# A change to a kernel

A Trainium2 kernel in Tile. Each change is traced through the code before it is run; then its result is given, and at the end why.

## The inputs

From the reference program:

~~~python
D_MODEL = 1024
BATCH = 1
SEQ = 256
DEPTH = 4
DEC_BATCH = 1
DEC_SEQ = 64
PAST_LEN = 512
CHUNK = 64
N_META = 16
N_MIXERS = 4
EXPAND = 2
E_WIDTH = EXPAND * D_MODEL
EPS = 1e-6
A_HEADS = 16
A_DK = E_WIDTH // A_HEADS
A_DV = E_WIDTH // A_HEADS
A_BLOCK = 16
B_WIDTH = E_WIDTH
B_BLOCKS = 8
B_BS = B_WIDTH // B_BLOCKS
B_CONV = 4
B_C = 8.0
C_HEADS = 16
C_NOPE = 128
C_ROPE = 64
C_V = E_WIDTH // C_HEADS
C_Q_LORA = 512
C_KV_LORA = 256
C_SCALE = (C_NOPE + C_ROPE) ** -0.5
ROPE_BASE = 10000.0
Q_BLOCK = 128
PAD_CHUNK = 2 ** 30
D_WIDTH = E_WIDTH
D_CONV = 31
NL_A = (DEPTH + 3) // 4
NL_B = (DEPTH + 2) // 4
NL_C = (DEPTH + 1) // 4
NL_D = DEPTH // 4
kernel_name = "hybrid_streaming_encoder_step"
F32 = jnp.float32
~~~

The reference program's inputs, by name, type and shape:

~~~text
x_prompt: float32 [1, 256, 1024]
x_sample: float32 [1, 64, 1024]
state_hgrn: float32 [1, 1, 16, 128, 128]
state_rglru_h: float32 [1, 1, 2048]
state_rglru_conv: float32 [1, 1, 3, 2048]
cache_mla_latent: float32 [1, 1, 528, 256]
cache_mla_rope: float32 [1, 1, 528, 64]
state_conformer_conv: float32 [1, 1, 30, 2048]
meta_tokens: float32 [16, 1024]
norm_pre: float32 [4, 1024]
norm_post: float32 [4, 1024]
a_w_in: float32 [1, 1024, 8192]
a_lb_logits: float32 [2, 2048]
a_norm_g: float32 [1, 128]
a_w_out: float32 [1, 2048, 1024]
b_w_in: float32 [1, 1024, 4096]
b_conv_w: float32 [1, 4, 2048]
b_conv_b: float32 [1, 2048]
b_wa: float32 [1, 8, 256, 256]
b_ba: float32 [1, 2048]
b_wx: float32 [1, 8, 256, 256]
b_bx: float32 [1, 2048]
b_lambda: float32 [1, 2048]
b_w_out: float32 [1, 2048, 1024]
c_w_in: float32 [1, 1024, 2880]
c_q_norm: float32 [1, 512]
c_kv_norm: float32 [1, 256]
c_w_uq: float32 [1, 512, 3072]
c_w_uk: float32 [1, 256, 2048]
c_w_uv: float32 [1, 256, 2048]
c_w_out: float32 [1, 2048, 1024]
d_w_in: float32 [1, 1024, 6144]
d_conv_w: float32 [1, 31, 2048]
d_conv_b: float32 [1, 2048]
d_ln_g: float32 [1, 2048]
d_ln_b: float32 [1, 2048]
d_w_out: float32 [1, 2048, 1024]
~~~

## The kernel

This version passes the check below. Parts that the changes do not touch are left out, as marked.

~~~python
import math
from contextlib import ExitStack
import numpy as np
import concourse.bacc as bacc
import concourse.bass as bass
import concourse.tile as tile
from concourse import mybir
F32 = mybir.dt.float32
F32R = mybir.dt.float32r
I32 = mybir.dt.int32
AF = mybir.ActivationFunctionType
OP = mybir.AluOpType
AX = mybir.AxisListType.X
PSUM = bass.MemoryType.PSUM
D = 1024
E = 2048
NS = 64
NP = 272
NT = NS + NP
NMETA = 16
NCACHE = 528
KD = D // 128
KE = E // 128
EPS = 1e-6
C_SCALE = 192.0 ** -0.5
DTAP = 31
PE_TAPS = 8
POOL_TAPS = 6
LN_SET = "natural_log_exp_and_others"
MPAR = {"a": 2, "b": 4, "c": 2, "d": 4}
VEC = {}
_n = 0
for _name, _w in (("npre", 32), ("npost", 32), ("lb0", 16), ("lb1", 16), ("ang", 1), ("bcw", 64), ("bcb", 16),
                  ("ba", 16), ("bx", 16), ("lam", 16), ("h0", 16), ("cqn", 4), ("ckn", 2), ("dcw", DTAP * 16),
                  ("dcb", 16), ("dlg", 16), ("dlb", 16), ("m0", 1), ("m1", 1)):
    VEC[_name] = (_n, _w)
    _n += _w
NVEC = _n
def out_groups(layer):
    mp = MPAR[layer]
    kg = 1024 // (128 * mp)
    return [(layer + "o1", i, 1024) for i in range(KE // kg)] + [(layer + "o2", m, 1024) for m in range(2 * mp, 16)]
def layer_groups(layer):
# ... lines 44 to 47 left out
    elif layer == "b":
        for n in range(8):
# ... lines 50 to 52 left out
            if n < 6:
                g += [("bg", 2 * n, 1024), ("bg", 2 * n + 1, 1024)]
        g += [("bg", j, 1024) for j in (12, 13, 14)] + [("bw", 7, 1024), ("bg", 15, 1024)]
    elif layer == "c":
        g += [("cq", i, 1024) for i in range(4)] + [("ck", i, 1024) for i in range(2)] + [("cp", 0, 1024)]
        ng = iter(range(16))
        cg = lambda n=1: [("cg", next(ng), 1024) for _ in range(n)]
        g += cg(4)
        g += [("cun", 0, 1024), ("cup", 0, 512), ("cuk", 0, 1024), ("cuv", 0, 1024)]
        for p in range(8):
            g += cg()
            g += [("cun", p + 1, 1024), ("cup", p + 1, 512)] if p < 7 else cg()
            if p % 2 and p < 7:
                g += [("cuk", (p + 1) // 2, 1024), ("cuv", (p + 1) // 2, 1024)]
            elif p in (0, 2, 4):
                g += cg()
    else:
        for j in range(16):
            g += [("db", j, 1024), ("da", j, 1024)]
            if 3 <= j < 13:
                g += [("dg", j - 3, 1024)]
        g += [("dg", j, 1024) for j in range(10, 16)]
    return g + out_groups(layer)
def all_groups(layers):
    return [x for l in layers for x in layer_groups(l)]
def _kxm(w, c0, n):
    k = w.shape[0] // 128
    return w[:, c0:c0 + n].reshape(k, 128, n).transpose(1, 0, 2)
# ... lines 81 to 108 left out
def _cols(a):
    a = np.asarray(a)
    n, c = a.shape
    return a.reshape(n, c // 128, 128).transpose(2, 0, 1).reshape(128, -1)
# ... lines 113 to 161 left out
OUTS = {"y": (128, KD, NT), "hg": (2, 128, 16, 128), "rh": (128, 2, 16), "rc": (128, 2, 16, 3), "lat": (128, 2, NT),
# ... lines 163 to 176 left out
class Weights:
    STAGE, SPLIT = 3, 5
    def __init__(self, tc, ctx, dram, groups):
        self.nc = tc.nc
        self.groups = groups
        self.off = np.cumsum([0] + [128 * n for _, _, n in groups])
        self.dram = dram
        self.stage = ctx.enter_context(tc.tile_pool(name="wstage", bufs=self.STAGE))
        self.split = ctx.enter_context(tc.tile_pool(name="wsplit", bufs=self.SPLIT))
        self.raw, self.parts = {}, {}
        self.nd = self.ns = self.cur = 0
    def dma(self, limit):
        while self.nd < min(limit, len(self.groups)):
            i = self.nd
            n = self.groups[i][2]
            t = self.stage.tile([128, 1024], F32, name="wraw")
            self.nc.sync.dma_start(t[:, :n], self.dram[int(self.off[i]):int(self.off[i + 1])].rearrange("(p n) -> p n", p=128))
            self.raw[i] = t
            self.nd += 1
    def tick(self):
        self.step()
        if self.ns - self.cur < 2:
            self.step()
    def step(self, lead=SPLIT - 2):
        i = self.ns
        if i < len(self.groups) and i <= self.cur + lead:
            self.dma(i + 1)
            n = self.groups[i][2]
            hi = self.split.tile([128, 1024], F32R, name="whi")
            lo = self.split.tile([128, 1024], F32R, name="wlo")
# ... lines 207 to 213 left out
    def second(self, i):
        if i in self.raw:
            hi, lo = self.parts[i]
            n = self.groups[i][2]
            self.nc.vector.tensor_tensor(lo[:, :n], self.raw.pop(i)[:, :n], hi[:, :n].bitcast(F32), op=OP.subtract)
    def get(self, name, idx):
        i = self.cur
        assert self.groups[i][:2] == (name, idx), (self.groups[i], name, idx)
        while self.ns <= i:
            self.step()
        self.second(i)
        self.cur += 1
        return self.parts.pop(i)
class Trunk:
    def __init__(self, tc, ctx, d, layers):
        self.tc, self.ctx, self.d, self.layers = tc, ctx, d, layers
        nc = self.nc = tc.nc
        self.V, self.A, self.G, self.PE = nc.vector, nc.scalar, nc.gpsimd, nc.tensor
        c = self.const = ctx.enter_context(tc.tile_pool(name="const", bufs=1))
        self.x = c.tile([128, KD, NT], F32, name="x")
        self.vec = c.tile([128, NVEC], F32, name="vec")
        self.ident = c.tile([128, 128], F32, name="ident")
        self.ones = c.tile([128, 128], F32, name="ones")
        self.eps = c.tile([128, 1], F32, name="eps")
        self.uh = c.tile([128, KD, NT], F32R, name="uh")
        self.ul = c.tile([128, KD, NT], F32R, name="ul")
        self.nrm = ctx.enter_context(tc.tile_pool(name="nrm", bufs=2))
        self.w = Weights(tc, ctx, d["wts"], all_groups(layers))
    def start(self):
        nc = self.nc
        for k in range(KD):
            nc.sync.dma_start(self.x[:, k], self.d["x0"][:, k])
        self.w.dma(Weights.STAGE)
        nc.scalar.dma_start(self.vec[:, :64], self.d["vec"][:, :64])
        nc.scalar.dma_start(self.vec[:, 64:], self.d["vec"][:, 64:])
        nc.scalar.dma_start(self.ident, self.d["k_ident"])
        self.V.memset(self.ones, 1.0)
        self.V.memset(self.eps, EPS)
    def col(self, name, i=0, n=1):
        o, _ = VEC[name]
        return self.vec[:, o + i:o + i + n]
    def pool(self, st, name, bufs, space=None):
        kw = {} if space is None else {"space": space}
        return st.enter_context(self.tc.tile_pool(name=name, bufs=bufs, reuse_waits="tile", **kw))
    def mm(self, out, l, r, start=True, stop=True):
        self.PE.matmul(out, l, r, start=start, stop=stop)
    def mm3(self, out, wh, wl, xh, xl, start, stop):
        self.mm(out, wh, xh, start, False)
        self.mm(out, wh, xl, False, False)
        self.mm(out, wl, xh, False, stop)
    def in_tile(self, name, idx):
        if self.early:
            self.w.tick()
            return self.early.pop((name, idx))
        if self.head is not None:
            self.open_psum()
        wh, wl = self.w.get(name, idx)
        out = self.acc()
        h = wh.rearrange("p (k c) -> p k c", k=KD)
        l = wl.rearrange("p (k c) -> p k c", k=KD)
        for k in range(KD):
            self.mm3(out[:, :NT], h[:, k], l[:, k], self.uh[:, k], self.ul[:, k], k == 0, k == KD - 1)
        self.w.tick()
        return out[:, :NT]
    def split(self, hi, lo, src):
        self.A.activation(hi, src, AF.Copy)
        self.V.tensor_tensor(lo, src, hi.bitcast(F32), op=OP.subtract)
    def rstd(self, ss, n, pool=None, name="rstd"):
        l = self.nrm.tile([128, NT], F32, name="lnss", bufs=1)
        r = (pool or self.nrm).tile([128, NT], F32, name=name)
        self.A.activation(l, ss, AF.Ln, scale=1.0 / n, bias=self.eps)
        self.A.activation(r, l, AF.Exp, scale=-0.5)
        return r
    def og_alloc(self, pool):
        self.oh = pool.tile([128, KE, NT], F32R, name="oh")
        self.ol = pool.tile([128, KE, NT], F32R, name="ol")
    def first_norm(self):
# ... lines 291 to 293 left out
        ss = hp.tile([128, 512], F32, name="hss")
        nc.scalar.preload_act_table_set(LN_SET)
        for k in range(KD):
            sq = self.nrm.tile([128, NT], F32, name="sq")
# ... lines 298 to 305 left out
    def first_tiles(self, i, r, upd):
        names = [g[:2] for g in layer_groups("abcd"[i])[:4]]
        hp = self.pool(self.head, "head4", 1, PSUM)
        accs = [hp.tile([128, 512], F32, name=f"hacc{j}") for j in range(4)]
# ... lines 310 to 312 left out
        for k in range(KD):
            u = self.nrm.tile([128, NT], F32, name="u32")
# ... lines 315 to 324 left out
        self.early = {n: a[:, :NT] for n, a in zip(names, accs)}
    def open_psum(self):
        assert not self.early
        self.head.close()
        self.head = None
        self.psum = ExitStack()
        self.psum_pools(self.psum)
    def outproj(self, i, layer, ready, close):
        nc, mp = self.nc, MPAR[layer]
        V, A, G = self.V, self.A, self.G
# ... lines 335 to 350 left out
        with ExitStack() as st:
            bp = self.pool(st, "bnd", 1)
            yg = bp.tile([128, KD, NT], F32, name="yg")
            sums = {n: bp.tile([128, NT], F32, name="sum" + n) for n in ("s" if last else "spqx")}
            tail = {}
            def add(n, m, t):
                if m == 7:
                    tail[n] = t
                elif m:
                    V.tensor_tensor(sums[n], sums[n], t, op=OP.add)
            def new(n, m):
                return sums[n] if m == 0 else bp.tile([128, NT], F32, name="sq" + n)
# ... lines 363 to 376 left out
            def xsq(m):
                q = new("x", m)
                A.activation(q, self.x[:, m], AF.Square)
                add("x", m, q)
# ... lines 381 to 385 left out
            S = {n: ps.tile([128, 512], F32, name="S" + n)[:, :NT] for n in "sqpx"}
            if last:
                S = {"s": S["s"]}
            pa = self.pool(pst, "bnd_a", 4, PSUM)
            todo = list(range(8))
            for m in range(mp, 8):
                acc = pa.tile([128, 512], F32, name="bacc")
# ... lines 393 to 416 left out
            if not last:
                t = bp.tile([128, NT], F32, name="sst")
# ... lines 419 to 423 left out
            def upd(k):
                t = bp.tile([128, NT], F32, name="xt")
                V.tensor_tensor(t, yg[:, k], r, op=OP.mult)
                V.tensor_tensor(self.x[:, k], self.x[:, k], t, op=OP.add)
# ... lines 428 to 435 left out
    def layer_a(self, i):
        nc, tc, V, A, G = self.nc, self.tc, self.V, self.A, self.G
        with ExitStack() as st0:
# ... lines 439 to 444 left out
            def psum_pools(ps):
                pacc = self.pool(ps, "a_acc", 2, PSUM)
                pp["p"] = self.pool(ps, "a_p", 2, PSUM)
                self.acc = lambda: pacc.tile([128, 512], F32, name="acc")
            self.psum_pools = psum_pools
            bank = lambda n: pp["p"].tile([128, 512], F32, name=n)
            scan = cp.tile([128, 704], F32, name="scan")
            tri = cp.tile([128, 128], I32, name="tri")
            nc.scalar.dma_start(scan, self.d["k_scan"])
            nc.scalar.dma_start(tri, self.d["k_tri"])
            c0, c1, n1 = (cp.tile([128, 16], F32, name=n) for n in ("c0", "c1", "n1"))
            mx, e0, e1 = (cp.tile([128, 16], F32, name=n) for n in ("lmx", "e0", "e1"))
# ... lines 457 to 467 left out
            th = cp.tile([128, 704], F32, name="th")
            sq = cp.tile([128, 704], F32, name="sqq")
            vv = cp.tile([128, 800], F32, name="vv")
            kc = cp.tile([128, 800], F32, name="kc")
            ats = [cp.tile([128, NT], F32, name=f"ats{j}") for j in range(2)]
# ... lines 473 to 480 left out
            U = {}
            def bl(t):
                return t[:, :704].rearrange("p (h b c) -> p h b c", h=2, c=32)
            def pr(z, o):
                return z[:, :, o:10:2]
            def scaled(out, z, f):
                V.tensor_tensor(out, z, f.unsqueeze(3).to_broadcast(list(z.shape)), op=OP.mult)
            def g_log(u):
                nc.scalar.preload_act_table_set(LN_SET)
                lf = w1.tile([128, 704], F32, name="lf")
# ... lines 491 to 494 left out
                kk = w1.tile([128, 704], F32, name="kk")
# ... lines 496 to 500 left out
            def g_scan(u):
                s = U[u]
                lf = s["lf"]
                cum = w1.tile([128, 704], F32, name="cum")
# ... lines 505 to 508 left out
                ek = w1.tile([128, 704], F32, name="ek")
                M = wk.tile([128, 2, 11], F32, name="M")
# ... lines 511 to 514 left out
            def g_small(u):
                s = U[u]
                M = s["M"]
                R, Dd, q2, k2, qf, kf = (wk.tile([128, 2, 11], F32, name=n) for n in ("R", "Dd", "q2", "k2", "qf", "kf"))
                pd = wk.tile([128, 2, 5], F32, name="pd")
                dc = wk.tile([128, 2], F32, name="dc")
# ... lines 521 to 537 left out
            def g_q(u):
                s = U[u]
                qt, kt = s["eq"], s["kk"]
                V.tensor_tensor(qt, sq, s["eq"], op=OP.mult)
                V.tensor_tensor(kt, kt, s["ek"], op=OP.mult)
                qc = wk.tile([128, 704], F32, name="qc")
                scaled(bl(kc), bl(kt), s["kf"])
                s.update(qt=qt, kt=kt, qc=qc)
            def g_k(u):
                s = U[u]
                qt, kt = s["qt"], s["kt"]
                q3, k3 = (w1.tile([128, 2, 5, 32], F32, name=n) for n in ("q3", "k3"))
                scaled(k3, bl(kt)[:, :, 0:10:2], pr(s["R"], 0))
                scaled(q3, bl(qt)[:, :, 1:10:2], pr(s["M"], 1))
                q6, k6 = (w1.tile([128, 2, 2, 64], F32, name=n) for n in ("q6", "k6"))
# ... lines 553 to 558 left out
            CH = ((0, 64), (64, 128), (192, 128), (320, 16))
            def tr(u, t, z, name):
                tp = bank("x")
                for n, (c, _) in enumerate(CH):
                    self.PE.transpose(tp[:, 128 * n:128 * n + 128], z[:, 352 * t + c:352 * t + c + 128], self.ident)
                o = w1.tile([128, 4, 128], F32, name=f"{name}{t}")
                A.activation(o.rearrange("p a b -> p (a b)"), tp, AF.Copy)
                U[u][name, t] = o
# ... lines 567 to 587 left out
            def upd(u, t):
# ... lines 589 to 593 left out
                sc = w1.tile([128, 2, 128], F32, name=f"sc{t}")
# ... lines 595 to 602 left out
            def out(u, t):
                s = U[u]
                h = 2 * u + t
                o = bank("o")
                st_ = {0: s["s0"][:, t], 2: s["sc", t][:, 0], 3: s["sc", t][:, 1]}
                for n, (c, w) in enumerate(CH):
                    self.mm(o[:, c:c + w], s["v", t][:w, n], ats[t][:w, c:c + w], True, n == 1)
                    if n != 1:
                        self.mm(o[:, c:c + w], st_[n], s["qc"][:, 352 * t + c:352 * t + c + w], False, True)
                q = wk.tile([128, NT], F32, name="osq")
                A.activation(q, o[:, :NT], AF.Square)
                s["o", t], s["osq", t] = o, q
            def fin(u, t):
                s = U[u]
                h = 2 * u + t
                ss = bank("y")
                self.mm(ss[:, :NT], self.ones, s["osq", t])
                r = self.rstd(ss[:, :NT], 128)
                n = w1.tile([128, NT], F32, name="on")
                V.scalar_tensor_tensor(n, s["o", t][:, :NT], self.col("ang"), r, op0=OP.mult, op1=OP.mult)
                V.tensor_tensor(n, n, s["sg"][:, t], op=OP.mult)
                self.split(self.oh[:, h], self.ol[:, h], n)
            def attend(u):
                return [lambda: (tr(u, 0, vv, "v"), tr(u, 1, vv, "v")),
                        lambda: (att(u, 0), tr(u, 0, kc, "k")),
                        lambda: (att(u, 1), tr(u, 1, kc, "k")),
                        lambda: (upd(u, 0), upd(u, 1)),
                        lambda: (out(u, 0), out(u, 1)),
                        lambda: (fin(u, 0), fin(u, 1))]
            gates = {("f", 1): g_log, ("i", 0): g_scan, ("i", 1): g_small, ("g", 0): g_q, ("g", 1): g_k}
            todo = []
            for u in range(8):
                sg = wk.tile([128, 2, NT], F32, name="sg")
                s0 = wk.tile([128, 2, 128], F32, name="s0")
                nc.sync.dma_start(s0, self.d["hs"][:, 2 * u:2 * u + 2])
                U[u] = {"sg": sg, "s0": s0, "sf": wk.tile([128, 2, 2, 128], F32, name="sf")}
# ... lines 639 to 656 left out
            def ready(k):
                if todo and (k % 2 == 0 or k >= 14):
                    todo.pop(0)()
                while todo and k >= 14:
                    todo.pop(0)()
            self.outproj(i, "a", ready, st.close)
    def layer_b(self, i):
        nc, tc, V, A, G = self.nc, self.tc, self.V, self.A, self.G
        T = 340
        with ExitStack() as st0:
# ... lines 667 to 672 left out
            def psum_pools(ps):
                pacc = self.pool(ps, "b_acc", 4, PSUM)
                pp["g"] = self.pool(ps, "b_gate", 4, PSUM)
                self.acc = lambda: pacc.tile([128, 512], F32, name="acc")
            self.psum_pools = psum_pools
            bh = cp.tile([128, 16, 3], F32, name="bh")
            nc.scalar.dma_start(bh, self.d["bh"])
            rc = cp.tile([128, 2, 16, 3], F32, name="rc")
            rh = cp.tile([128, 2, 16], F32, name="rh")
            ext = [cp.tile([128, 2, T + 4], F32, name=f"ext{j}") for j in range(2)]
# ... lines 683 to 685 left out
            sp4, sn4, ha, hx, t0 = (cp.tile([128, 16], F32, name=n) for n in ("sp4", "sn4", "ha", "hx", "spt"))
# ... lines 687 to 697 left out
            U = {}
            def conv(n, t):
                e = ext[n % 2]
                if t == 0:
                    U[n]["xc"] = wk.tile([128, 2, T], F32, name="xc")
                xc = U[n]["xc"]
                c = 2 * n + t
                V.tensor_scalar(xc[:, t], e[:, t, 0:T], self.col("bcw", c), self.col("bcb", c), op0=OP.mult, op1=OP.add)
                for j in range(1, 4):
                    V.scalar_tensor_tensor(xc[:, t], e[:, t, j:j + T], self.col("bcw", 16 * j + c), xc[:, t],
                                           op0=OP.mult, op1=OP.add)
                G.tensor_copy(rc[:, 0, c], e[:, t, 64:67])
                G.tensor_copy(rc[:, 1, c], e[:, t, 339:342])
            def conv_split(n):
                xh = wk.tile([128, 2, T], F32R, name="xh")
                xl = wk.tile([128, 2, T], F32R, name="xl")
                self.split(xh, xl, U[n]["xc"])
                U[n].update(xh=xh, xl=xl)
            def gate(n):
# ... lines 717 to 720 left out
                tr, ti = (w1.tile([128, 2, T], F32, name=z) for z in ("tr", "ti"))
                for o, b, g in ((tr, ha, 0), (ti, hx, 1)):
                    for t in range(2):
                        a = pp["g"].tile([128, 512], F32, name="gacc")[:, :T]
# ... lines 725 to 730 left out
            def decay(n):
                s = U[n]
                av, tz, w = (w1.tile([128, 2, T], F32, name=z) for z in ("av", "tz", "w"))
                for t in range(2):
                    c = slice(2 * n + t, 2 * n + t + 1)
                    A.activation(av[:, t], s["tr"][:, t], AF.Exp, scale=sn4[:, c], bias=sn4[:, c])
                    A.activation(tz[:, t], s["tr"][:, t], AF.Tanh, scale=sp4[:, c], bias=sp4[:, c])
                G.tensor_tensor(w, av, av, op=OP.mult)
                s.update(av=av, tz=tz, w=w)
            def mult(n):
                s = U[n]
                V.scalar_tensor_tensor(s["ti"], s["ti"], 1.0, s["xc"], op0=OP.add, op1=OP.mult)
                V.scalar_tensor_tensor(s["w"], s["w"], 1.0, s["tz"], op0=OP.add, op1=OP.mult)
            def root(n):
                s = U[n]
                A.activation(s["w"], s["w"], AF.Sqrt)
                G.memset(s["w"][:, :, 67:68], 1.0)
                G.memset(s["av"][:, :, 64:67], 0.0)
                V.scalar_tensor_tensor(s["ti"], s["ti"], 0.5, s["w"], op0=OP.mult, op1=OP.mult)
                G.memset(s["ti"][:, :, 64:67], 0.0)
            def recur(n):
                s = U[n]
                h = w1.tile([128, 2, T], F32, name="h")
                for t in range(2):
                    V.tensor_tensor_scan(h[:, t], s["av"][:, t], s["ti"][:, t], self.col("h0", 2 * n + t), op0=OP.mult, op1=OP.add)
                G.tensor_copy(rh[:, 0, 2 * n:2 * n + 2], h[:, :, 63])
                G.tensor_copy(rh[:, 1, 2 * n:2 * n + 2], h[:, :, 338])
                og = w1.tile([128, 2, NT], F32, name="og")
                V.scalar_tensor_tensor(og[:, :, :NS], h[:, :, :NS], 0.5, s["sg"][:, :, :NS], op0=OP.mult, op1=OP.mult)
                V.scalar_tensor_tensor(og[:, :, NS:], h[:, :, 67:339], 0.5, s["sg"][:, :, NS:], op0=OP.mult, op1=OP.mult)
                z = slice(2 * n, 2 * n + 2)
                self.split(self.oh[:, z], self.ol[:, z], og)
            def gtile(n, t):
                if t == 0:
                    U[n]["sg"] = wk.tile([128, 2, NT], F32, name="sgb", bufs=3)
                a = self.in_tile("bg", 2 * n + t)
                tg = w1.tile([128, NT], F32, name="tg")
                A.activation(tg, a, AF.Tanh, scale=0.5)
                V.scalar_tensor_tensor(U[n]["sg"][:, t], tg, 1.0, a, op0=OP.add, op1=OP.mult)
# ... lines 770 to 801 left out
            def ready(k):
                if steps and (k % 2 == 0 or k >= 12):
                    steps.pop(0)()
                while steps and k >= 14:
                    steps.pop(0)()
            nc.sync.dma_start(self.d["rc"], rc)
            def close():
                nc.sync.dma_start(self.d["rh"], rh)
                st.close()
            self.outproj(i, "b", ready, close)
    def layer_c(self, i):
        nc, tc, V, A, G = self.nc, self.tc, self.V, self.A, self.G
        NK = NCACHE + NS
        with ExitStack() as st:
            keep = self.pool(st, "c_keep", 1)
            sg = keep.tile([128, KE, NT], F32, name="sg")
# ... lines 818 to 821 left out
            def psum_pools(ps):
                pacc = self.pool(ps, "c_acc", 2, PSUM)
                pp["p"] = self.pool(ps, "c_p1", 1, PSUM)
                self.acc = lambda: pacc.tile([128, 512], F32, name="acc")
            self.psum_pools = psum_pools
            bank = lambda n: pp["p"].tile([128, 512], F32, name=n)
# ... lines 828 to 830 left out
            rp = cp.tile([128, 2, NT], F32, name="rp")
            pm = cp.tile([128, 2, 64], F32, name="pm")
            keyt = cp.tile([128, 2, NK], F32, name="keyt")
            keyk = cp.tile([128, 5, 256], F32, name="keyk")
            kps = cp.tile([128, NK], F32, name="kps")
# ... lines 836 to 844 left out
            def rope(out, ps):
                t = self.nrm.tile([128, NT], F32, name="u32")
                V.tensor_tensor(out, ps, rp[:, 0], op=OP.mult)
                V.tensor_tensor(t[0:64], ps[64:128], rp[0:64, 1], op=OP.mult)
                V.tensor_tensor(t[64:128], ps[0:64], rp[64:128, 1], op=OP.mult)
                V.tensor_tensor(out, out, t, op=OP.add)
            def gtile(n):
                a = self.in_tile("cg", n)
                t = self.nrm.tile([128, NT], F32, name="sq")
                A.activation(t, a, AF.Tanh, scale=0.5)
                V.scalar_tensor_tensor(sg[:, n], t, 1.0, a, op0=OP.add, op1=OP.mult)
            qr = wt.tile([128, 4, NT], F32, name="qr")
            kr = wt.tile([128, 2, NT], F32, name="kvr")
            qsq = wt.tile([128, NT], F32, name="qsq")
            ksq = wt.tile([128, NT], F32, name="ksq")
            for name, z, sq, n in (("cq", qr, qsq, 4), ("ck", kr, ksq, 2)):
                for j in range(n):
                    a = self.in_tile(name, j)
                    A.activation(z[:, j], a, AF.Copy)
                    q = sq if j == 0 else self.nrm.tile([128, NT], F32, name="sq")
# ... lines 865 to 867 left out
            kpe = cp.tile([128, NT], F32, name="kpe")
# ... lines 869 to 875 left out
            qh = cp.tile([128, 4, NT], F32R, name="qh")
            ql = cp.tile([128, 4, NT], F32R, name="ql")
            ckv = cp.tile([128, 2, NT], F32, name="ckv")
            kvh = cp.tile([128, 2, NP], F32R, name="kvh")
            kvl = cp.tile([128, 2, NP], F32R, name="kvl")
# ... lines 881 to 893 left out
            kp = cp.tile([128, 2, NP], F32, name="kp")
# ... lines 895 to 906 left out
            for t in range(2):
                z = tm.tile([128, 432], F32, name=f"Pp{t}")
                G.memset(z, 0.0)
                mx = tm.tile([128, 3], F32, name=f"mx{t}")
                sm = tm.tile([128, 3], F32, name=f"sm{t}")
# ... lines 912 to 915 left out
            def load_pair(p):
                uk = wk.tile([128, 2, 256], F32, name="ukt")
                uv = wk.tile([128, 2, 256], F32, name="uv")
                nc.sync.dma_start(uk, self.d["ukt"][:, 2 * p:2 * p + 2])
                o = int(self.w.off[self.w.groups.index(("cuv", p // 2, 1024))])
                src = self.d["wts"][o:o + 128 * 1024].rearrange("(p k c) -> p k c", p=128, k=2)
                nc.sync.dma_start(uv, src[:, :, 256 * (p % 2):256 * (p % 2) + 256])
                pairw[p] = (uk, uv)
            def queries(p, part):
                if part == 0:
                    load_pair(p)
                    hi, lo = self.w.get("cun", p)
                    qn = wk.tile([128, 2, NT], F32, name="qn")
                    Q[p] = {"qn": qn}
                    n = 2
                else:
                    hi, lo = self.w.get("cup", p)
                    n = 1
                h = hi[:, :512 * n].rearrange("p (k c) -> p k c", k=4)
                l = lo[:, :512 * n].rearrange("p (k c) -> p k c", k=4)
                for t in range(n):
                    a = self.acc()[:, :NT]
                    z = slice(128 * t, 128 * t + 128)
                    for k in range(4):
                        self.mm3(a, h[:, k, z], l[:, k, z], qh[:, k], ql[:, k], k == 0, k == 3)
                    self.w.tick()
                    if part == 0:
                        A.activation(qn[:, t], a, AF.Copy)
                    else:
                        qp = wk.tile([128, NT], F32, name="qp")
                        rope(qp, a)
                        qs = wk.tile([128, 2, 64], F32, name="qs")
                        V.tensor_tensor(qs, qp[:, :NS].unsqueeze(1).to_broadcast([128, 2, 64]), pm, op=OP.mult)
                        Q[p].update(qp=qp, qs=qs)
            def keys(qd):
# ... lines 951 to 953 left out
                kn = wk.tile([128, 4, NP], F32, name="kn")
# ... lines 955 to 962 left out
            def values(qd):
# ... lines 964 to 966 left out
                vt = wk.tile([128, 3, 512], F32, name="vt")
# ... lines 968 to 975 left out
            def s_qabs(p):
                uk, qn = pairw[p][0], Q[p]["qn"]
                a = misc()
                for l in range(2):
                    for t in range(2):
                        self.mm(a[:, 128 * l + 64 * t:128 * l + 64 * t + 64], uk[:, t, 128 * l:128 * l + 128], qn[:, t, :NS])
                q = tm.tile([128, 2, 128], F32, name="qabs")
                A.activation(q.rearrange("p a b -> p (a b)"), a[:, :256], AF.Copy)
                Q[p]["qa"] = q
            def s_score(p):
                s = pp["p"].tile([128, 2, 512], F32, name="ss")
                qa, qs = Q[p]["qa"], Q[p]["qs"].rearrange("p a b -> p (a b)")
                for b in range(2):
                    z = slice(296 * b, 296 * b + 296)
                    self.mm(s[:, b, :296], qa[:, 0], keyt[:, 0, z], True, False)
                    self.mm(s[:, b, :296], qa[:, 1], keyt[:, 1, z], False, False)
                    self.mm(s[:, b, :296], qs, kps[:, z], False, True)
                m2 = tm.tile([128, 2], F32, name="smx")
                mx = tm.tile([128, 1], F32, name="smx1")
                sm = tm.tile([128, 1], F32, name="ssm")
                P = tm.tile([128, NK], F32, name="Ps")
                V.tensor_reduce(m2, s[:, :, :296], axis=AX, op=OP.max)
                V.tensor_reduce(mx, m2, axis=AX, op=OP.max)
                V.tensor_scalar(mx, mx, -C_SCALE, None, op0=OP.mult)
                A.activation(P.rearrange("p (a b) -> p a b", a=2), s[:, :, :296], AF.Exp, scale=C_SCALE, bias=mx, accum_out=sm)
# ... lines 1001 to 1003 left out
            def s_tr(p):
                P = Q[p]["P"]
                a, b = bank("pt"), misc()
                for j in range(4):
                    self.PE.transpose(a[:, 128 * j:128 * j + 128], P[:, 128 * j:128 * j + 128], self.ident)
                self.PE.transpose(b[:80, :128], P[:, 512:], self.ident)
                pt = tm.tile([128, 5, 128], F32, name="spt")
                A.activation(pt[:, :4].rearrange("p a b -> p (a b)"), a, AF.Copy)
                V.tensor_copy(pt[:80, 4], b[:80, :128])
                Q[p]["pt"] = pt
            def s_olat(p):
                pt = Q[p]["pt"]
                a = misc()
                for l in range(2):
                    for j in range(5):
                        w = 128 if j < 4 else 80
                        self.mm(a[:, 128 * l:128 * l + 128], keyk[:w, j, 128 * l:128 * l + 128], pt[:w, j], j == 0, j == 4)
                o = tm.tile([128, 2, 128], F32, name="olat")
                A.activation(o.rearrange("p a b -> p (a b)"), a[:, :256], AF.Copy)
                Q[p]["ol"] = o
            def s_out(p):
                uv, o = pairw[p][1], Q[p]["ol"]
                a = misc()
                for t in range(2):
                    for l in range(2):
                        self.mm(a[:, 64 * t:64 * t + 64], uv[:, l, 128 * t:128 * t + 128], o[:, l, 64 * t:64 * t + 64], l == 0, l == 1)
                z = sg[:, 2 * p:2 * p + 2, :NS]
                V.scalar_tensor_tensor(z, a[:, :128].rearrange("p (a b) -> p a b", a=2), 0.5, z, op0=OP.mult, op1=OP.mult)
            QT = ((0, 16, 416, 16), (16, 128, 0, 144), (144, 128, 144, 272))
            def p_score(p, t):
                s = bank("sp")
                kn = quadw[p // 2][0][:, 2 * (p % 2) + t]
                qn, qp = Q[p]["qn"][:, t, NS:], Q[p]["qp"][:, NS:]
                for q0, nq, c, nk in QT:
                    self.mm(s[:nq, c:c + nk], qn[:, q0:q0 + nq], kn[:, :nk], True, False)
                    self.mm(s[:nq, c:c + nk], qp[:, q0:q0 + nq], kp[:, t, :nk], False, True)
                P, mx, sm = Pp[t]
                parts = ((0, 64, 0, 80, 0), (64, 128, 0, 144, 0), (0, 64, 144, 208, 1), (64, 128, 144, 272, 1), (0, 16, 416, 16, 2))
                for r0, r1, c, n, j in parts:
                    V.tensor_reduce(mx[r0:r1, j:j + 1], s[r0:r1, c:c + n], axis=AX, op=OP.max)
                V.tensor_scalar(mx, mx, -C_SCALE, None, op0=OP.mult)
                for r0, r1, c, n, j in parts:
                    A.activation(P[r0:r1, c:c + n], s[r0:r1, c:c + n], AF.Exp, scale=C_SCALE, bias=mx[r0:r1, j:j + 1],
                                 accum_out=sm[r0:r1, j:j + 1])
                rs = tm.tile([128, 3], F32, name="rs")
                V.reciprocal(rs, sm)
                V.tensor_scalar(P[:, :144], P[:, :144], rs[:, 0:1], None, op0=OP.mult)
                V.tensor_scalar(P[:, 144:416], P[:, 144:416], rs[:, 1:2], None, op0=OP.mult)
                V.tensor_scalar(P[:16, 416:], P[:16, 416:], rs[:16, 2:3], None, op0=OP.mult)
            def p_tr(p, t):
                P = Pp[t][0]
                a, b = bank("pt"), misc()
                tr = self.PE.transpose
                tr(a[:, 0:128], P[:, 16:144], self.ident)
                tr(a[:, 128:256], P[:, 160:288], self.ident)
                tr(a[:, 256:384], P[:, 288:416], self.ident)
                tr(b[:16, 0:16], P[:16, 416:432], self.ident[:16, :16])
                tr(b[:16, 16:144], P[:, 0:16], self.ident)
                tr(b[:16, 144:272], P[:, 144:160], self.ident)
                pt = tm.tile([128, 384], F32, name="ppt")
                pm_ = tm.tile([16, NP], F32, name="ppm")
                A.activation(pt, a[:, :384], AF.Copy)
                V.tensor_copy(pm_, b[:16, :NP])
                H[p, t] = (pt, pm_)
            def p_out(p, t):
                pt, pm_ = H.pop((p, t))
                vt = quadw[p // 2][1]
                z = slice(128 * (2 * (p % 2) + t), 128 * (2 * (p % 2) + t) + 128)
                o = bank("o")
                self.mm(o[:, :NP], vt[:16, 0, z], pm_, True, False)
                self.mm(o[:, 16:NP], vt[:, 1, z], pt[:, :256], False, False)
                self.mm(o[:, 144:NP], vt[:, 2, z], pt[:, 256:], False, True)
                h = 2 * p + t
                V.scalar_tensor_tensor(sg[:, h, NS:], o[:, :NP], 0.5, sg[:, h, NS:], op0=OP.mult, op1=OP.mult)
# ... lines 1078 to 1082 left out
            for p in range(8):
# ... lines 1084 to 1090 left out
                if p < 7:
                    queries(p + 1, 0)
                else:
                    gtile(next(ng))
                p_score(p, 0)
                s_tr(p)
                if p < 7:
# ... lines 1098 to 1101 left out
                if p in (0, 2, 4):
# ... lines 1103 to 1106 left out
                p_out(p, 0)
                if p % 2 and p < 7:
                    values((p + 1) // 2)
            p_tr(7, 1)
# ... lines 1111 to 1114 left out
            def ready(k):
                for j in ((0, 1, 2) if k == 0 else (k + 2,)):
                    if j < KE:
                        self.split(self.oh[:, j], self.ol[:, j], sg[:, j])
            self.outproj(i, "c", ready, lambda: None)
    def layer_d(self, i):
        nc, tc, V, A, G = self.nc, self.tc, self.V, self.A, self.G
        T = 366
        with ExitStack() as st:
            cp = self.pool(st, "d_keep", 1)
            stw = ExitStack()
            ep = self.pool(stw, "d_const", 1)
            wk = self.pool(stw, "d_work", 2)
            w3 = self.pool(stw, "d_work3", 3)
            w4 = self.pool(stw, "d_work4", 4)
            pp = {}
            def psum_pools(ps):
                pacc = self.pool(ps, "d_acc", 4, PSUM)
                pp["c"] = self.pool(ps, "d_cv", 4, PSUM)
                self.acc = lambda: pacc.tile([128, 512], F32, name="acc")
            self.psum_pools = psum_pools
            NPT, NGT = PE_TAPS, POOL_TAPS
            dh = ep.tile([128, 16, 30], F32, name="dh")
            nc.scalar.dma_start(dh, self.d["dh"])
            G.tensor_scalar(dh, dh, 2.0, None, op0=OP.mult)
            cc = ep.tile([128, 2, 16, 30], F32, name="cc")
            NX = 5
            ext = [ep.tile([128, 396], F32, name=f"dext{j}") for j in range(NX)]
            for e in ext:
                G.memset(e[:, 94:124], 0.0)
            dw = ep.tile([128, DTAP * 16], F32, name="dw")
            V.tensor_scalar(dw, self.col("dcw", 0, DTAP * 16), 0.5, None, op0=OP.mult)
            wh = ep.tile([128, NPT * 16], F32R, name="dwh")
            wl = ep.tile([128, NPT * 16], F32, name="dwl")
            A.activation(wh, dw[:, :NPT * 16], AF.Copy)
            V.tensor_tensor(wl, dw[:, :NPT * 16], wh.bitcast(F32), op=OP.subtract)
            onesE = cp.tile([128, 128], F32, name="onesE")
            V.memset(onesE, 1.0 / E)
            call = cp.tile([128, KE, NT], F32, name="call")
            sg = cp.tile([128, KE, NT], F32, name="dsg")
            s1 = cp.tile([128, NT], F32, name="s1")
            s2 = cp.tile([128, NT], F32, name="s2")
            cv, bg, ag, late = {}, [], [], []
            def tap(n, j):
                return dw[:, 16 * n + j:16 * n + j + 1]
            def diags(j):
                h = wk.tile([128, NPT, 128], F32R, name="dgh")
                l = wk.tile([128, NPT, 128], F32R, name="dgl")
                for n in range(NPT):
                    c = slice(16 * n + j, 16 * n + j + 1)
                    A.activation(h[:, n], self.ident, AF.Copy, scale=wh[:, c].bitcast(F32))
                    A.activation(l[:, n], self.ident, AF.Copy, scale=wl[:, c])
                    yield
                cv[j, "dg"] = h, l
            def pool_taps(j):
                for n in range(NPT, NPT + NGT):
                    conv_pool(j, n)
                    yield
                cv[j, "pd"] = True
            def conv_pe(j):
                while (j, "dg") not in cv:
                    pump_act(1)
                (h, l), (eh, el) = cv.pop((j, "dg")), cv.pop((j, "e"))
                c = cv[j] = pp["c"].tile([128, 512], F32, name="cv")
                for n in range(NPT):
                    z = slice(n, n + T)
                    self.mm3(c[:, :T], h[:, n], l[:, n], eh[:, z], el[:, z], n == 0, n == NPT - 1)
            def conv_pool(j, n):
                e = ext[j % NX]
                if n == NPT:
                    p = cv[j, "p"] = w4.tile([128, T], F32, name="gp")
                    A.activation(p, e[:, n:n + T], AF.Copy, scale=tap(n, j))
                else:
                    q = w3.tile([128, T], F32, name="gq")
                    A.activation(q, e[:, n:n + T], AF.Copy, scale=tap(n, j))
                    G.tensor_tensor(cv[j, "p"], cv[j, "p"], q, op=OP.add)
            def conv_dve(js):
                for n in range(NPT + NGT, DTAP):
                    for j in js:
                        c = cv[j]
                        V.scalar_tensor_tensor(c[:, :T], ext[j % NX][:, n:n + T], tap(n, j), c[:, :T], op0=OP.mult, op1=OP.add)
                        yield
                for j in js:
                    c = cv[j]
                    while (j, "pd") not in cv:
                        pump_act(1)
                    V.tensor_tensor(c[:, :T], c[:, :T], cv.pop((j, "p")), op=OP.add)
                    yield
                    late.append(lambda j=j, c=c: finish(j, c))
            def finish(j, c):
                b = self.col("dcb", j)
                A.activation(call[:, j, :NS], c[:, :NS], AF.Identity, bias=b)
                A.activation(call[:, j, NS:], c[:, 94:T], AF.Identity, bias=b)
                q = s2 if j == 0 else self.nrm.tile([128, NT], F32, name="sq")
# ... lines 1209 to 1211 left out
                elif j < 15:
                    G.tensor_tensor(s1, s1, call[:, j], op=OP.add)
                    G.tensor_tensor(s2, s2, q, op=OP.add)
                else:
                    cv["q15"] = q
            def pump_act(n):
                while n and ag:
                    try:
                        next(ag[0])
                        n -= 1
                    except StopIteration:
                        ag.pop(0)
            def pump(n, na=3):
                while late:
                    late.pop(0)()
                pump_act(na)
                while n and bg:
                    try:
                        next(bg[0])
                        n -= 1
                    except StopIteration:
                        bg.pop(0)
            def gtile(j):
                A.activation(sg[:, j], self.in_tile("dg", j), AF.Silu)
            for j in range(16):
                e = ext[j % NX]
                if j >= 4 and j % 2 == 0:
                    while len(bg) > 1:
                        pump(1)
                t = wk.tile([128, NT], F32, name="sig")
                b = self.in_tile("db", j)
                A.activation(t, b, AF.Tanh, scale=0.5)
                pump(5)
                a = self.in_tile("da", j)
                G.tensor_copy(e[:, 0:30], dh[:, j])
                pump(5)
                V.scalar_tensor_tensor(e[:, 124:396], t[:, NS:], 1.0, a[:, NS:], op0=OP.add, op1=OP.mult)
                V.scalar_tensor_tensor(e[:, 30:94], t[:, :NS], 1.0, a[:, :NS], op0=OP.add, op1=OP.mult)
                eh = wk.tile([128, 396], F32R, name="eh")
                el = wk.tile([128, 396], F32R, name="el")
                A.activation(eh, e, AF.Copy)
                cv[j, "e"] = eh, el
                ag.append(diags(j))
                ag.append(pool_taps(j))
                if j == 1:
                    self.open_psum()
                if j:
                    conv_pe(j - 1)
                    if j % 2 == 0:
                        bg.append(conv_dve((j - 2, j - 1)))
                pump(3)
                V.tensor_tensor(el, e, eh.bitcast(F32), op=OP.subtract)
                pump(2)
                G.tensor_scalar(cc[:, 0, j], e[:, 64:94], 0.5, None, op0=OP.mult)
                G.tensor_scalar(cc[:, 1, j], e[:, 366:396], 0.5, None, op0=OP.mult)
                if 3 <= j < 13:
                    gtile(j - 3)
                    pump(5)
            gtile(10)
            conv_pe(15)
            bg.append(conv_dve((14, 15)))
            pump(8)
            for j in (11, 12, 13):
                gtile(j)
                pump(9 if j < 13 else 1000)
            pump(0)
            nc.sync.dma_start(self.d["cc"], cc)
            mu, m2 = (pp["c"].tile([128, 512], F32, name="cv")[:, :NT] for _ in range(2))
            self.mm(mu, onesE, s1, True, False)
            self.mm(m2, onesE, s2, True, False)
            self.mm(mu, onesE, call[:, 15], False, True)
            self.mm(m2, onesE, cv["q15"], False, True)
            gtile(14)
            nc.scalar.preload_act_table_set(LN_SET)
            var = self.nrm.tile([128, NT], F32, name="sq")
            A.activation(var, mu, AF.Square)
            V.tensor_tensor(var, m2, var, op=OP.subtract)
            A.activation(var, var, AF.Ln, bias=self.eps)
            A.activation(m2, var, AF.Exp, scale=-0.5)
            stw.close()
            self.og_alloc(self.pool(st, "og", 1))
            tpool = self.pool(st, "d_t", 5)
            T1 = {}
            def norm(k):
                t = T1[k] = tpool.tile([128, NT], F32, name="dt")
                V.tensor_tensor(t, call[:, k], mu, op=OP.subtract)
                V.tensor_tensor(t, t, m2, op=OP.mult)
                A.activation(t, t, AF.Silu, scale=self.col("dlg", k), bias=self.col("dlb", k))
            def ready(k, ahead=0):
                for j in (range(4) if k < 0 else (k + 4,)):
                    if j < KE:
                        norm(j)
                for j in (range(3) if k < 0 else (k + 3,)):
                    if j < KE:
                        G.tensor_tensor(T1[j], T1[j], sg[:, j], op=OP.mult)
                for j in (range(2) if k < 0 else (k + 2,)):
                    if j < KE:
                        self.split(self.oh[:, j], self.ol[:, j], T1.pop(j))
            ready(-1)
            gtile(15)
            self.outproj(i, "d", ready, lambda: None)
def build(nc, arrays, layers="abcd"):
    d = {}
    for n, a in arrays.items():
        d[n] = nc.dram_tensor(f"in_{n}_dram", a.shape, mybir.dt.from_np(a.dtype), kind="ExternalInput").ap()
    for n, s in OUTS.items():
        d[n] = nc.dram_tensor(f"out_{n}_dram", s, F32, kind="ExternalOutput").ap()
    with tile.TileContext(nc) as tc, ExitStack() as ctx:
        t = Trunk(tc, ctx, d, layers)
        ctx.enter_context(tc.manual_schedule())
        t.start()
        t.first_tiles("abcd".index(layers[0]), t.first_norm(), lambda k: None)
        for l in layers:
            getattr(t, "layer_" + l)("abcd".index(l))
def kernel(**inputs):
    from concourse.bass_utils import run_bass_kernel_spmd
    nc = bacc.Bacc("TRN2", target_bir_lowering=False, num_devices=1)
    arrays = pack({k: np.asarray(v) for k, v in inputs.items()}, "abcd")
    build(nc, arrays)
    r = run_bass_kernel_spmd(nc, [{f"in_{k}_dram": v for k, v in arrays.items()}], core_ids=[0]).results[0]
    return unpack({k: r[f"out_{k}_dram"] for k in OUTS})
~~~

## The check

Each version is built for the chip and then run in the instruction-level simulator with its race detector on. The run must end, and the outputs must be finite and agree with the reference within bounds. A version can fail by a data race, a semaphore race, a deadlock, NaN or inf, wrong values, a read of memory that it has not written, or a refusal by the build. The simulator fills memory that was never written with NaN and refuses most reads of bytes that still belong to an earlier tile. Tile gives a tile its slot at its first write; tiles of one tag take their slots in the order in which the code first writes them, while other ready work may be reordered; a deadlock over slots is found when the kernel is built.

## Change 1, to the kernel above

~~~diff
--- before.py
+++ after.py
@@ -25,6 +25,7 @@
 C_SCALE = 192.0 ** -0.5
 DTAP = 31
 PE_TAPS = 8
+PE_TAPS_END = 16
 POOL_TAPS = 6
 LN_SET = "natural_log_exp_and_others"
 MPAR = {"a": 2, "b": 4, "c": 2, "d": 4}
@@ -1037,6 +1038,9 @@
                 for q0, nq, c, nk in QT:
                     self.mm(s[:nq, c:c + nk], qn[:, q0:q0 + nq], kn[:, :nk], True, False)
                     self.mm(s[:nq, c:c + nk], qp[:, q0:q0 + nq], kp[:, t, :nk], False, True)
+                H[p, t] = s
+            def p_soft(p, t):
+                s = H.pop((p, t))
                 P, mx, sm = Pp[t]
                 parts = ((0, 64, 0, 80, 0), (64, 128, 0, 144, 0), (0, 64, 144, 208, 1), (64, 128, 144, 272, 1), (0, 16, 416, 16, 2))
                 for r0, r1, c, n, j in parts:
@@ -1094,11 +1098,13 @@
                     gtile(next(ng))
                 p_score(p, 0)
                 s_tr(p)
+                p_soft(p, 0)
                 if p < 7:
                     queries(p + 1, 1)
                 s_olat(p)
                 p_score(p, 1)
                 p_tr(p, 0)
+                p_soft(p, 1)
                 if p in (0, 2, 4):
                     gtile(next(ng))
                 elif p in (1, 3, 5):
@@ -1138,16 +1144,18 @@
             nc.scalar.dma_start(dh, self.d["dh"])
             G.tensor_scalar(dh, dh, 2.0, None, op0=OP.mult)
             cc = ep.tile([128, 2, 16, 30], F32, name="cc")
-            NX = 5
+            NX = 7
+            npe = lambda j: PE_TAPS_END if j >= 14 else NPT
+            NPM = max(NPT, PE_TAPS_END)
             ext = [ep.tile([128, 396], F32, name=f"dext{j}") for j in range(NX)]
             for e in ext:
                 G.memset(e[:, 94:124], 0.0)
             dw = ep.tile([128, DTAP * 16], F32, name="dw")
             V.tensor_scalar(dw, self.col("dcw", 0, DTAP * 16), 0.5, None, op0=OP.mult)
-            wh = ep.tile([128, NPT * 16], F32R, name="dwh")
-            wl = ep.tile([128, NPT * 16], F32, name="dwl")
-            A.activation(wh, dw[:, :NPT * 16], AF.Copy)
-            V.tensor_tensor(wl, dw[:, :NPT * 16], wh.bitcast(F32), op=OP.subtract)
+            wh = ep.tile([128, NPM * 16], F32R, name="dwh")
+            wl = ep.tile([128, NPM * 16], F32, name="dwl")
+            A.activation(wh, dw[:, :NPM * 16], AF.Copy)
+            V.tensor_tensor(wl, dw[:, :NPM * 16], wh.bitcast(F32), op=OP.subtract)
             onesE = cp.tile([128, 128], F32, name="onesE")
             V.memset(onesE, 1.0 / E)
             call = cp.tile([128, KE, NT], F32, name="call")
@@ -1157,31 +1165,33 @@
             cv, bg, ag, late = {}, [], [], []
             def tap(n, j):
                 return dw[:, 16 * n + j:16 * n + j + 1]
-            def diags(j):
+            def diags(j, n0):
                 h = wk.tile([128, NPT, 128], F32R, name="dgh")
                 l = wk.tile([128, NPT, 128], F32R, name="dgl")
                 for n in range(NPT):
-                    c = slice(16 * n + j, 16 * n + j + 1)
+                    c = slice(16 * (n0 + n) + j, 16 * (n0 + n) + j + 1)
                     A.activation(h[:, n], self.ident, AF.Copy, scale=wh[:, c].bitcast(F32))
                     A.activation(l[:, n], self.ident, AF.Copy, scale=wl[:, c])
                     yield
-                cv[j, "dg"] = h, l
+                cv[j, "dg", n0] = h, l
             def pool_taps(j):
-                for n in range(NPT, NPT + NGT):
+                for n in range(npe(j), npe(j) + NGT):
                     conv_pool(j, n)
                     yield
                 cv[j, "pd"] = True
             def conv_pe(j):
-                while (j, "dg") not in cv:
-                    pump_act(1)
-                (h, l), (eh, el) = cv.pop((j, "dg")), cv.pop((j, "e"))
+                eh, el = cv.pop((j, "e"))
                 c = cv[j] = pp["c"].tile([128, 512], F32, name="cv")
-                for n in range(NPT):
-                    z = slice(n, n + T)
-                    self.mm3(c[:, :T], h[:, n], l[:, n], eh[:, z], el[:, z], n == 0, n == NPT - 1)
+                for n0 in range(0, npe(j), NPT):
+                    while (j, "dg", n0) not in cv:
+                        pump_act(1)
+                    h, l = cv.pop((j, "dg", n0))
+                    for n in range(NPT):
+                        z = slice(n0 + n, n0 + n + T)
+                        self.mm3(c[:, :T], h[:, n], l[:, n], eh[:, z], el[:, z], n0 + n == 0, n0 + n == npe(j) - 1)
             def conv_pool(j, n):
                 e = ext[j % NX]
-                if n == NPT:
+                if n == npe(j):
                     p = cv[j, "p"] = w4.tile([128, T], F32, name="gp")
                     A.activation(p, e[:, n:n + T], AF.Copy, scale=tap(n, j))
                 else:
@@ -1189,7 +1199,7 @@
                     A.activation(q, e[:, n:n + T], AF.Copy, scale=tap(n, j))
                     G.tensor_tensor(cv[j, "p"], cv[j, "p"], q, op=OP.add)
             def conv_dve(js):
-                for n in range(NPT + NGT, DTAP):
+                for n in range(npe(js[0]) + NGT, DTAP):
                     for j in js:
                         c = cv[j]
                         V.scalar_tensor_tensor(c[:, :T], ext[j % NX][:, n:n + T], tap(n, j), c[:, :T], op0=OP.mult, op1=OP.add)
@@ -1235,7 +1245,7 @@
                 A.activation(sg[:, j], self.in_tile("dg", j), AF.Silu)
             for j in range(16):
                 e = ext[j % NX]
-                if j >= 4 and j % 2 == 0:
+                if j >= 5 and j % 2:
                     while len(bg) > 1:
                         pump(1)
                 t = wk.tile([128, NT], F32, name="sig")
@@ -1247,18 +1257,17 @@
                 pump(5)
                 V.scalar_tensor_tensor(e[:, 124:396], t[:, NS:], 1.0, a[:, NS:], op0=OP.add, op1=OP.mult)
                 V.scalar_tensor_tensor(e[:, 30:94], t[:, :NS], 1.0, a[:, :NS], op0=OP.add, op1=OP.mult)
-                eh = wk.tile([128, 396], F32R, name="eh")
-                el = wk.tile([128, 396], F32R, name="el")
+                eh = w3.tile([128, 396], F32R, name="eh")
+                el = w3.tile([128, 396], F32R, name="el")
                 A.activation(eh, e, AF.Copy)
                 cv[j, "e"] = eh, el
-                ag.append(diags(j))
+                for n0 in range(0, npe(j), NPT):
+                    ag.append(diags(j, n0))
                 ag.append(pool_taps(j))
-                if j == 1:
-                    self.open_psum()
-                if j:
-                    conv_pe(j - 1)
-                    if j % 2 == 0:
-                        bg.append(conv_dve((j - 2, j - 1)))
+                if j >= 2:
+                    conv_pe(j - 2)
+                    if j % 2:
+                        bg.append(conv_dve((j - 3, j - 2)))
                 pump(3)
                 V.tensor_tensor(el, e, eh.bitcast(F32), op=OP.subtract)
                 pump(2)
@@ -1267,7 +1276,10 @@
                 if 3 <= j < 13:
                     gtile(j - 3)
                     pump(5)
+            conv_pe(14)
+            pump(8)
             gtile(10)
+            pump(5)
             conv_pe(15)
             bg.append(conv_dve((14, 15)))
             pump(8)
~~~

### Trace

1. Hunks in order.
   - `PE_TAPS_END = 16` is a new constant.
   - Layer c: `p_score` is cut at `H[p, t] = s`, and the rest becomes `p_soft`. `p_soft(p, 0)` goes after `s_tr(p)` and `p_soft(p, 1)` after `p_tr(p, 0)`. This touches bank "sp", dict `H` and tiles `Pp`.
   - Layer d: `NX` goes from 5 to 7, `npe(j)` is 16 for j >= 14, and `dwh`/`dwl` grow to 256 columns.
   - `diags(j, n0)`, `pool_taps`, `conv_pe`, `conv_pool` and `conv_dve` follow `npe`. This touches tags "dgh", "dgl" and "cv".
   - The drain test moves to odd j >= 5.
   - `eh`/`el` move to `w3`. `conv_pe` lags by two, pairs are appended at odd j, and `open_psum` at j == 1 goes.
   - Tail: `conv_pe(14)`, `pump(8)`, `gtile(10)`, `pump(5)`, `conv_pe(15)`.

2. Layer c: can `H` mix up a score and a transposed pair? `p_score(p, 1)` stores `H[p, 1]`, `p_tr(p, 0)` stores `H[p, 0]`, and `p_soft(p, 1)` pops `H[p, 1]`. `p_soft(p, 0)` has already popped its own key. The keys stay apart, and `p_tr(7, 1)` comes after every `p_soft`. Bank "sp" of t = 0 is last read in `p_soft(p, 0)`, before the first write of t = 1. The pool's buffer count is left out, but even one buffer fits that order. `Pp[0]` is read by `p_tr(p, 0)` after `p_soft(p, 0)` has written it.

3. Is PSUM opened in time without the j == 1 call? `first_tiles` takes four groups: db0, da0, db1, da1. At j = 2 `early` is empty and `head` is set, so `in_tile("db", 2)` calls `open_psum`. `conv_pe(0)` follows in the same trip, with `pp["c"]` set. This closes.

4. Space. Growth is 2·1584 (`dext`) + 2·512 (`dwh`, `dwl`) + 2·1584 (`eh`, `el`), or 7360 bytes. The printed tiles live in layer d sum to about 205,000 bytes against about 208 KiB. The left-out lines may hold a few more, so the total is not exact, but nothing printed passes the limit.

5. `ext`, `eh`, `gp`. ext of j = 14 reuses that of 7, whose pair (6, 7) ends near j = 11. `eh` has three slots, so `eh(j)` follows `eh(j-3)`, last read by `conv_pe(j-3)` in trip j - 1. `gp(14)` takes the slot of `gp(10)`, whose last read must be checked in the count below. The tap columns 16n + j for n up to 15 stay below 256, and the PE, Pool and DVE ranges for 14 and 15 are 0–15, 16–21 and 22–30.

6. "dgh" has two slots. `diags(j, 0)` normally starts after `conv_pe(j-2)` is traced, so the reuse is ordered. For the end, count ACT steps at three per pump. At the append of j = 14 two pool steps of 13 remain. Two pumps in trip 14 take those and 4 steps of `diags(14, 0)`. Two pumps in trip 15 take the last 4 and 2 steps of `diags(14, 8)`. That writes the slot of `dgh(13)` before `conv_pe(13)` is traced. Is this a cycle? ACT waits for `conv_pe(13)` on PE. That needs `eh`, `el` and the diagonals of 13, all earlier, and the "cv" slot of 9, released by `finish(9)` in trip 13. PE needs no later ACT work to reach it, so ACT only stalls.

7. "cv" has four slots, so tile j takes that of j - 4, whose last reader is `finish(j-4)` on ACT. Early trip: pair (0, 1) has 17·2 + 2 = 36 yields. It is appended at j = 3, then pumps give 10 in trip 3, 20 in trip 4 and 10 before the append of trip 5, 40 in all. `finish(0)` is traced before `conv_pe(4)` at j = 6. Middle trips repeat this.

8. Last trips. Pair (8, 9), appended at j = 11, gets 10 + 20 + 10 and ends before the append at j = 13. Pair (10, 11) is appended there. `if 3 <= j < 13` no longer adds `pump(5)`. Trip 13 gives 3 + 2 = 5, and trip 14 gives 5 + 5 + 3 + 2 = 15, making 20. At j = 15 `len(bg)` is 1, so the drain loop does nothing. Two `pump(5)` make 30, and `pump(3)`, `pump(2)` make 35.

9. What has yield 35 done? The second loop does `V.tensor_tensor(...)`, `yield`, then `late.append(...)`. Yield 35 is the sum for 10, so `gp(10)` has been read, which closes step 5. `finish(10)` is not yet even in `late`.

10. Now the tail. `conv_pe(14)` is traced next, and its first matmul needs the slot of `cv(10)`, still owed a read by `finish(10)`. Inside it only `pump_act` runs, which does not touch `bg` or `late`. `pump(8)` drains `late` first, while it is empty, then steps `bg`. That puts `finish(10)` and `finish(11)` into `late`, without issuing them. `gtile(10)` follows: `in_tile("dg", 10)` puts matmuls on PE behind `conv_pe(14)`, and `A.activation(sg[:, j], ..., AF.Silu)` waits for them. Only the later `pump(5)` issues `finish(10)`, on ACT behind that Silu.

11. Is the ring closed? `conv_pe(14)` waits for `finish(10)`. That stands behind the Silu of dg 10 on ACT, the Silu waits for dg 10's matmuls, and those stand behind `conv_pe(14)` on PE. The Trainium skill says ScalarE's queue is strict FIFO and that matmuls start and complete in program order, so the hardware cannot step round it once the streams are in this order. The old tail avoided it: pair (10, 11) was appended at j = 12 and finished long before `conv_pe(15)`.

12. Could the builder put `finish(10)` ahead of the Silu? Ready work may be reordered in general, but `build` enters `tc.manual_schedule()`, which points to the written order. How far that holds cannot be read here, and this is the remaining doubt.

13. Weighing. Layer c, the indices, the tap ranges and the rotation of `eh` and `ext` hold. The "cv" rotation at `conv_pe(14)` forms a wait ring between PE and ACT in the written order, certain if that order is kept. The forecast is a deadlock over the slot of `cv(10)`, found at build.

Verdict before the run: it deadlocks (chance of passing: 23 in 100).

### Result

The version deadlocked.

~~~text
DeadlockException: Deadlock detected!
Tile cv_13073 (needed by I-13074, InstMatmult from kernel.py::260) is waiting for a slot of tag 'cv' (without tag= or offset=, a tile's tag is its name) of pool 'd_cv' (bufs=4); all of that tag's slots are held by cv_12550, cv_12731, cv_12885, cv_13028.
Tile wraw_13376 (needed by I-13377, InstDMACopy from kernel.py::194) is waiting for a slot of tag 'wraw' (without tag= or offset=, a tile's tag is its name) of pool 'wstage' (bufs=3); all of that tag's slots are held by wraw_13007, wraw_13170, wraw_13329.
If the tiles on a line above must be live at the same time, raise bufs= for their tag or give some of them another tag.
  line 1342, in kernel: build(nc, arrays)
  line 1331, in build: with tile.TileContext(nc) as tc, ExitStack() as ctx:
~~~

## Trying a fix

Steps 8 to 11 found this fault. The message's `cv_13073`, waiting on pool `d_cv`, matches tile 14; its four holders match tiles 10 to 13. `finish(10)` is to be issued before `conv_pe(14)`, so pair (10, 11) is drained first. The waiting `wraw` is a consequence.

~~~diff
--- before.py
+++ after.py
@@ -1277,4 +1277,6 @@
                     gtile(j - 3)
                     pump(5)
+            while len(bg) > 1:
+                pump(1)
             conv_pe(14)
             pump(8)
~~~

Two pumps suffice: the first reaches yield 36 and queues `finish(10)`, the second issues it and queues `finish(11)`. `pump(8)` issues that before the Silu of dg 10, freeing the slot for `conv_pe(15)`. The six extra ACT steps are exactly `pool_taps(14)`, whose `gp` slot was read at yield 35, so no step of `diags(15, 0)` comes early. SBUF space is unchanged. Left-out lines and faults hidden by the build's stop remain the main risk. Chance of passing: 84 in 100.

The patched version passed the check.

The pass bears out the cause. The two-pump count follows from the code, and the run does not show it. The patched version was not run on a chip. It cures the fault and keeps the change whole, with no added wait on an engine: only written order moves, `pool_taps(14)` included. Another place to mend, untested, is the tail's order: `pump(5)` before `gtile(10)` would also issue `finish(10)` ahead of the Silu.

## Why change 1 failed

The rule that decides the case comes from the rotation of the four "cv" slots and the in-order queues of ScalarE and TensorE under `tc.manual_schedule()`, which keeps the written order: where the read that frees a slot is on ScalarE, as in `finish`, it must be issued before any ScalarE instruction that needs matmuls queued behind that slot's next first write.

In the kernel before change 1, pair (10, 11) was appended at j = 12 and `finish(10)` was issued in trip 14, before `conv_pe(14)` at j = 15.

On a chip. The build stops while the instructions are being ordered, so no program exists and nothing reaches a chip.

The trace in hindsight. The forecast was right. Steps 8 to 11 decided it, and their counts recount as 40 calls for pair (8, 9), then 5, 20 and 35 for pair (10, 11). The ScalarE backlog of step 6 and the 7360 bytes of step 4 also hold.

One statement is false: step 2 says that the buffer count of the "sp" pool is left out, but the printed line `pp["p"] = self.pool(ps, "c_p1", 1, PSUM)` gives one buffer. Its conclusion stands, since it was argued for one buffer as well.

Step 12 left open whether the builder might hoist `finish(10)`; the result shows that it did not break the ring. Step 4 could not close its total, and the patched version, which adds no tile, passed the build. The trace did not foresee the 'wraw' wait. It was gone in the patched version, so it needed no repair of its own.

By the same counts the moved drain test at odd j never iterates, which the trace noted for j = 15 alone.

To carry over. When a change delays the work that frees a rotating PSUM slot, count the generator calls up to the next first write at the loop's tail, and check that the freeing read is issued before any instruction on its own engine that needs matmuls queued behind that write.
